# A change to a kernel

A Trainium2 kernel in Tile for eight cores. Each change is traced through the code before it is run; then its result is given, and at the end why.

## The inputs

From the reference program:

~~~python
D_MODEL = 1024
BATCH = 1
SEQ = 256
DEPTH = 2
N_MIXERS = 2
N_A_LAYERS = (DEPTH + 1) // 2
N_B_LAYERS = DEPTH // 2
HGRN_EXPAND = 128
HGRN_HEADS = D_MODEL // HGRN_EXPAND
HGRN_FDIM = HGRN_HEADS * HGRN_EXPAND
HGRN_IDIM = D_MODEL // HGRN_HEADS
HGRN_CHUNK = 64
ATTN_HEADS = 8
ATTN_HEAD_DIM = D_MODEL // ATTN_HEADS
MOBA_BLOCK = 256
MOBA_TOPK = 3
MOBA_QCHUNK = 32
REL_BUCKETS = 32
REL_MAX_DISTANCE = 1024
D_FF = -(-(8 * D_MODEL) // (3 * 256)) * 256
RMS_EPS = 1e-6
kernel_name = "hgrn2_moba_interleaved_hybrid"
_drawn_inputs = setup_float32
def setup_float32(seed: int = 0) -> dict:
    key = jax.random.key(0)
    ks = jax.random.split(key, 14)
    nrm = lambda k, shape, fan_in: jax.random.normal(k, shape, jnp.float32) * (fan_in ** -0.5)
    gain = lambda k, shape: 1.0 + 0.02 * jax.random.normal(k, shape, jnp.float32)
    return {
        "x": jax.random.normal(ks[0], (BATCH, SEQ, D_MODEL), jnp.float32),
        "norm_mix": gain(ks[1], (DEPTH, D_MODEL)),
        "norm_ffn": gain(ks[2], (DEPTH, D_MODEL)),
        "hgrn_w_in": nrm(ks[3], (N_A_LAYERS, D_MODEL, 2 * HGRN_FDIM + 2 * D_MODEL), D_MODEL),
        "hgrn_lb_logits": 1.0 + 0.1 * jax.random.normal(ks[4], (N_A_LAYERS + 1, HGRN_FDIM), jnp.float32),
        "hgrn_out_norm": gain(ks[5], (N_A_LAYERS, D_MODEL)),
        "hgrn_w_out": nrm(ks[6], (N_A_LAYERS, D_MODEL, D_MODEL), D_MODEL),
        "moba_w_in": nrm(ks[7], (N_B_LAYERS, D_MODEL, 3 * D_MODEL), D_MODEL),
        "moba_w_out": nrm(ks[8], (N_B_LAYERS, D_MODEL, D_MODEL), D_MODEL),
        "rel_bias_table": 0.5 * jax.random.normal(ks[9], (REL_BUCKETS, ATTN_HEADS), jnp.float32),
        "ffn_w13": nrm(ks[10], (DEPTH, D_MODEL, 2 * D_FF), D_MODEL),
        "ffn_w2": nrm(ks[11], (DEPTH, D_FF, D_MODEL), D_FF),
        "final_norm": gain(ks[12], (D_MODEL,)),
    }
def setup_float32(seed=0):
    import zlib
    import numpy as np
    out = dict(_drawn_inputs(seed))
    spreads = {}
    factors = {'norm_mix': 3.82,
     'norm_ffn': 2.915,
     'hgrn_lb_logits': 6.041,
     'hgrn_out_norm': 4.554,
     'final_norm': 2.883}
    for name, (base, spread) in spreads.items():
        noise = np.random.default_rng([zlib.crc32(name.encode()), seed]).standard_normal(out[name].shape)
        drawn = base * np.exp(spread * noise) if base else spread * noise
        out[name] = __import__('jax').numpy.asarray(drawn.astype(out[name].dtype))
    for name, factor in factors.items():
        out[name] = (out[name] * factor).astype(out[name].dtype)
    return out
def setup_inputs():
    return {k: jnp.asarray(v).astype(jnp.bfloat16) for k, v in setup_float32(0).items()}
~~~

## The kernel

This version passes the check below.

~~~python
import numpy as np
import ml_dtypes
import concourse.bass as bass
from concourse import mybir
from concourse.masks import make_identity
AXES = ("core_a", "core_b", "hbm")
BF = mybir.dt.bfloat16
F32 = mybir.dt.float32
F16 = mybir.dt.float16
ET = mybir.EngineType
AF = mybir.ActivationFunctionType
ALU = mybir.AluOpType
AX = mybir.AxisListType
EPS = 1e-6
GROUPS = [list(range(8))]
BUCKET_STARTS = list(range(17)) + [21, 27, 35, 46, 59, 77, 99, 128, 166, 216]
def input_shard_spec():
    return {
        "hgrn_lb_logits": (None, AXES),
        "hgrn_out_norm": (None, AXES),
        "hgrn_w_out": (None, None, AXES),
        "moba_w_out": (None, None, AXES),
        "rel_bias_table": (None, AXES),
        "ffn_w2": (None, AXES, None),
        "final_norm": (AXES,),
    }
LEVELS = (16, 8, 4, 2, 1, 32, 64)
def _level_mats():
    p = np.arange(128)[:, None]
    t = np.arange(128)[None, :]
    u = p <= t
    decay = []
    for hs in LEVELS:
        mid = (t // (2 * hs)) * (2 * hs) + hs
        decay.append(u != (p < mid))
    decay += [~u, u]
    blk = p // 32 == np.arange(4)[None, :]
    q, j = p % 32, np.arange(32)[None, :]
    masks = [q == j]
    for hs in LEVELS[:5]:
        start = (j // (2 * hs)) * (2 * hs)
        masks.append((j >= start + hs) & (q < start + hs) & (q >= start))
    return np.concatenate(decay, axis=1), blk, np.concatenate(masks, axis=1)
def _buckets():
    hot = np.zeros((33, 384), np.float32)
    for j in range(383):
        dist = j - 127
        if dist < 0:
            hot[32, j] = -1e30
        else:
            b = max(i for i, s in enumerate(BUCKET_STARTS) if s <= dist)
            hot[b, j] = 1.0
    return hot
def kernel(tc, ins, outs):
    nc = tc.nc
    out = outs[0]
    bf = ml_dtypes.bfloat16
    decay, blk, masks = _level_mats()
    c_anti = nc.inline_tensor(np.eye(128)[::-1].astype(bf), name="c_anti")
    c_gm = nc.inline_tensor(decay.astype(bf), name="c_gm")
    c_blk = nc.inline_tensor(blk.astype(bf), name="c_blk")
    c_mask = nc.inline_tensor(masks.astype(bf), name="c_mask")
    c_hot = nc.inline_tensor(_buckets().astype(bf), name="c_hot")
    rrow = nc.dram_tensor("rrow", [1, 384], BF)
    with (
        nc.allow_low_precision(reason="16-bit activations"),
        tc.sbuf_pool(name="const", bufs=1) as cp,
        tc.sbuf_pool(name="act", bufs=2) as ap_,
        tc.psum_pool(name="ps", bufs=1) as pp,
        tc.manual_schedule(engines={ET.PE, ET.Activation, ET.DVE, ET.SP, ET.Pool}),
    ):
        held = []
        banks = [pp.tile([128, 512], F32, name=f"bank{i}") for i in range(8)]
        wps = banks.pop()
        def psum(dt=F32, hold=False):
            t = banks.pop(0)
            (held if hold else banks).append(t)
            return t[:] if dt == F32 else t[:].bitcast(dt)
        V, S, G, T = nc.vector, nc.scalar, nc.gpsimd, nc.tensor
        wz = cp.tile([128, 512], BF, name="wz")
        V.memset(wz[:], 0.0)
        def warm(n):
            for _ in range(n):
                T.matmul(wps[:], wz[:, 0:128], wz[:], start=True, stop=True)
        x = ins["x"]
        x_tok = [cp.tile([128, 1024], BF, name=f"x_tok{h}") for h in range(2)]
        ident = cp.tile([128, 128], BF, name="ident")
        rows_a = cp.tile([16, 128], BF, name="rows_a")
        rows_b = cp.tile([19, 128], BF, name="rows_b")
        lbrow = cp.tile([128, 2, 128], BF, name="lbrow")
        S.dma_start(out=rows_a[:], in_=ins["norm_mix"].rearrange("l (k p) -> (l k) p", p=128))
        nc.sync.dma_start(out=x_tok[0][:], in_=x[0, 0:128, :])
        pid = nc.sync.partition_id()
        S.dma_start(out=x_tok[1][:], in_=x[0, 128:256, :])
        blk = cp.tile([128, 4], BF, name="blk")
        lowi, lows = (cp.tile([128, 9], mybir.dt.int32, name=n) for n in ("lowi", "lows"))
        low = cp.tile([128, 9], F32, name="low")
        G.iota(lowi[:], [[0, 9]], channel_multiplier=1)
        make_identity(nc, ident[:])
        G.dma_start(out=lbrow[:], in_=ins["hgrn_lb_logits"][:, :].partition_broadcast(128))
        G.dma_start(out=blk[:], in_=c_blk[:])
        for l, hs in enumerate((128,) + LEVELS + (128,)):
            V.memset(lows[:, l:l + 1], hs.bit_length() - 1)
        V.tensor_tensor(lowi[:], lowi[:], lows[:], ALU.logical_shift_right)
        V.tensor_scalar(lowi[:], lowi[:], 1, None, ALU.bitwise_and)
        V.tensor_scalar(low[:], lowi[:], 1.0, None, ALU.subtract)
        S.preload_act_table_set("natural_log_exp_and_others")
        win = cp.tile([128, 4, 8, 128], BF, name="win")
        wv = ins["hgrn_w_in"][0].rearrange("(k p) (j c) -> p k j c", p=128, j=4)
        def load_win(j):
            nc.sync.dma_start(out=win[:, j], in_=wv[:, :, j, bass.ds(pid * 128, 128)])
        load_win(1)
        load_win(0)
        gm = cp.tile([128, 9, 128], BF, name="gm")
        gmv = c_gm[:].rearrange("p (l t) -> p l t", l=9)
        nc.sync.dma_start(out=gm[:, 0:5], in_=gmv[:, 0:5])
        nc.sync.dma_start(out=gm[:, 5:9], in_=gmv[:, 5:9])
        load_win(3)
        load_win(2)
        mask = cp.tile([128, 6, 32], BF, name="mask")
        nc.sync.dma_start(out=mask[:], in_=c_mask[:].rearrange("p (l t) -> p l t", l=6))
        nc.sync.dma_start(out=rows_b[0:16, :], in_=ins["norm_ffn"].rearrange("l (k p) -> (l k) p", p=128))
        nc.sync.dma_start(out=rows_b[16:17, :], in_=ins["hgrn_out_norm"][:, :])
        nc.sync.dma_start(out=rows_b[17:19, :], in_=ins["hgrn_lb_logits"][:, :])
        xo = cp.tile([128, 2, 128], BF, name="xo")
        nc.sync.dma_start(out=xo[:], in_=x[0].rearrange("(h t) c -> t h c", h=2)[:, :, bass.ds(pid * 128, 128)])
        wo = [cp.tile([128, 8, 128], BF, name=f"wo{i}") for i in range(2)]
        nc.sync.dma_start(out=wo[0][:], in_=ins["hgrn_w_out"][0].rearrange("(k p) c -> p k c", p=128))
        w13 = [cp.tile([128, 8, 2, 352], BF, name=f"w13_{i}") for i in range(2)]
        w2 = [cp.tile([128, 3, 1024], BF, name=f"w2_{i}") for i in range(2)]
        wm = cp.tile([128, 8, 3, 128], BF, name="wm")
        def load_w13(i):
            v = ins["ffn_w13"][i].rearrange("(k p) (j c) -> p k j c", p=128, j=2)
            for kk in range(4):
                for j in range(2):
                    nc.sync.dma_start(out=w13[i][:, kk * 2:kk * 2 + 2, j, :],
                                      in_=v[:, kk * 2:kk * 2 + 2, j, bass.ds(pid * 352, 352)])
        def load_w2a(i):
            nc.sync.dma_start(out=w2[i][:, 0:2, :], in_=ins["ffn_w2"][i, 0:256, :].rearrange("(a p) c -> p a c", p=128))
        def load_w2b(i):
            nc.sync.dma_start(out=w2[i][0:96, 2, :], in_=ins["ffn_w2"][i, 256:352, :])
        rel = cp.tile([33, 1], BF, name="rel")
        V.memset(rel[32:33, :], 1.0)
        hot = cp.tile([33, 384], BF, name="hot")
        nc.sync.dma_start(out=hot[:], in_=c_hot[:])
        nc.sync.dma_start(out=rel[0:32, :], in_=ins["rel_bias_table"][:, :])
        load_w13(0)
        anti = cp.tile([128, 128], BF, name="anti")
        fgain = cp.tile([128, 128], BF, name="fgain")
        ones = cp.tile([128, 1], BF, name="ones")
        V.memset(ones[:], 1.0 / 1024)
        mhalf = cp.tile([128, 1], F32, name="mhalf")
        V.memset(mhalf[:], -0.5)
        epsc = cp.tile([128, 1], F32, name="epsc")
        V.memset(epsc[:], EPS)
        identf = cp.tile([128, 128], F32, name="identf")
        V.tensor_copy(identf[:], ident[:])
        ident16 = cp.tile([128, 128], F16, name="ident16")
        V.tensor_copy(ident16[:], ident[:])
        nm = cp.tile([128, 9, 128], BF, name="nm")
        for l in range(9):
            V.tensor_scalar(nm[:, l], ident[:], low[:, l:l + 1], None, ALU.mult)
        rect = [cp.tile([128, 128], F16, name=f"rect{h}") for h in range(2)]
        for h in range(2):
            G.memset(rect[h][:], 0.0)
        pw = cp.tile([128, 1], F32, name="pw")
        G.tensor_tensor(pw[:], epsc[:], mhalf[:], ALU.pow)
        warm(6)
        xT = cp.tile([128, 8, 256], F16, name="xT")
        rsx = [cp.tile([128, 1], F32, name=f"rsx{h}") for h in range(2)]
        pst = [[psum(BF) for q in range(2)] for h in range(2)]
        cola = cp.tile([128, 16], F32, name="cola")
        for h in range(2):
            for k in range(8):
                T.transpose(pst[h][k // 4][:, (k % 4) * 128:(k % 4 + 1) * 128], x_tok[h][:, k * 128:(k + 1) * 128], ident[:])
                if h == 0 and k == 3:
                    psc = psum(BF)
                    T.transpose(psc[:, 0:16], rows_a[:], ident[0:16, 0:16])
                    V.tensor_copy(cola[:], psc[:, 0:16])
        HS = [slice(0, 128), slice(128, 256)]
        def xevac(h, q):
            V.tensor_tensor(
                xT[:, q * 4:(q + 1) * 4, HS[h]],
                pst[h][q][:, 0:512].rearrange("p (k t) -> p k t", k=4),
                cola[:, q * 4:(q + 1) * 4].unsqueeze(2).to_broadcast([128, 4, 128]), ALU.mult)
        lbd, lbu, sp, lbb = (cp.tile([128, 128], F32, name=n) for n in ("lbd", "lbu", "sp", "lbb"))
        G.tensor_tensor(lbd[:], lbrow[:, 0, :], lbrow[:, 1, :], ALU.subtract)
        G.tensor_scalar(lbd[:], lbd[:], -41.0, 40.0, ALU.max, ALU.min)
        xevac(0, 0)
        xevac(0, 1)
        junk, ss, ls = [], [], []
        for h in range(2):
            junk.append(ap_.tile([128, 1024], BF, name="junk"))
            ss.append(ap_.tile([128, 1], F32, name="ss"))
            ls.append(ap_.tile([128, 1], F32, name="ls"))
        def xsq(h):
            S.activation(junk[h][:], x_tok[h][:], AF.Square, accum_out=ss[h][:])
        def xln(h):
            S.activation(ls[h][:], ss[h][:], AF.Ln, scale=1.0 / 1024, bias=epsc[:])
        def xex(h):
            S.activation(rsx[h][:], ls[h][:], AF.Exp, scale=-0.5)
        xsq(0)
        xln(0)
        xsq(1)
        xex(0)
        S.activation(lbu[:], lbd[:], AF.Exp)
        xln(1)
        S.activation(sp[:], lbu[:], AF.Ln, bias=1.0)
        xex(1)
        G.tensor_tensor(lbd[:], lbd[:], sp[:], ALU.subtract)
        S.activation(lbb[:], lbd[:], AF.Exp)
        def rstd_of(dst, src, scale):
            tmp = ap_.tile([128, 1], F32, name="rtmp")
            V.tensor_scalar(tmp[:], src, scale, EPS, ALU.mult, ALU.add)
            G.tensor_tensor(dst, tmp[:], mhalf[:], ALU.pow)
        def row_mm(psr, col):
            T.matmul(psr, col.to_broadcast([128, 128]), identf[:], start=True, stop=True)
        def buf(name, n, dt=BF):
            return [cp.tile([128, 8, n], dt, name=f"{name}{h}") for h in range(2)]
        r_o = buf("r_o", 65, F32)
        r_h = [buf(f"r_h{i}", 128) for i in range(3)]
        r_f = [buf(f"r_f{i}", 128) for i in range(2)]
        r_a = buf("r_a", 128)
        r_out = buf("r_out", 65, F32)
        allbufs = [t[:] for b in (r_o, *r_h, *r_f, r_a, r_out) for t in b]
        with tc.collective(replica_groups=GROUPS, shared_outs=allbufs, sems=16) as cc:
            sems = list(cc.sems)
            def gather(dst, src):
                s = sems.pop(0)
                n = cc.remote_dma_broadcast_einops(dst[:], src[:], remote_sem=s, repeat="R p f -> S p R f")
                cc.wait_inc(s, n, acquire=[dst[:]])
            def a2a(dst, src):
                s = sems.pop(0)
                n = cc.remote_dma_broadcast_einops(dst[:], src[:], remote_sem=s, rearrange="R p S f -> S p R f")
                cc.wait_inc(s, n, acquire=[dst[:]])
            def gate_load(t):
                G.memset(t, 0.0)
            def tiles(nm, dt=F32):
                return [cp.tile([128, 128], dt, name=f"{nm}{h}") for h in range(2)]
            zc, ez, lez, l1, l2, n1 = (tiles(n) for n in ("zc", "ez", "lez", "l1", "l2", "n1"))
            g, nl = tiles("g", F16), tiles("nl", F16)
            psf = [psum(), psum()]
            def fproj(h):
                for k in range(8):
                    T.matmul(psf[h][:, 0:128], xT[:, k, HS[h]], win[:, 1, k, :], start=k == 0, stop=k == 7)
            def zclip(h):
                V.tensor_scalar(zc[h][:], psf[h][:, 0:128], rsx[h][:], -80.0, ALU.mult, ALU.max)
            def n1add(h):
                G.tensor_scalar(n1[h][:], zc[h][:], 87.0, None, ALU.min)
                G.tensor_tensor(n1[h][:], n1[h][:], sp[:], ALU.add)
            def nladd(h):
                G.tensor_tensor(nl[h][:], n1[h][:], l1[h][:], ALU.add)
            def lezmul(h):
                V.tensor_tensor(lez[h][:], ez[h][:], lbb[:], ALU.mult)
            def gsub(h):
                V.tensor_tensor(g[h][:], l2[h][:], l1[h][:], ALU.subtract)
            fproj(0)
            warm(2)
            xevac(1, 0)
            zclip(0)
            n1add(0)
            xevac(1, 1)
            S.activation(ez[0][:], zc[0][:], AF.Exp, scale=-1.0)
            S.activation(l1[0][:], ez[0][:], AF.Ln, bias=1.0)
            fproj(1)
            psr = psum()
            rbx = cp.tile([128, 256], F32, name="rbx")
            for h in range(2):
                row_mm(psr[:, HS[h]], rsx[h][:])
            psq = psum()
            for k in range(8):
                T.matmul(psq[:, 0:256], win[:, 0, k, :], xT[:, k, :], start=k == 0, stop=k == 7)
            nladd(0)
            lezmul(0)
            zclip(1)
            n1add(1)
            S.activation(l2[0][:], lez[0][:], AF.Ln, bias=1.0)
            S.activation(ez[1][:], zc[1][:], AF.Exp, scale=-1.0)
            gsub(0)
            lezmul(1)
            S.activation(l1[1][:], ez[1][:], AF.Ln, bias=1.0)
            S.activation(l2[1][:], lez[1][:], AF.Ln, bias=1.0)
            S.copy(rbx[:], psr[:, 0:256])
            nladd(1)
            gsub(1)
            pe_e = {}
            e = [cp.tile([128, 9, 128], F16, name=f"e{h}") for h in range(2)]
            qx = [cp.tile([128, 9, 128], F16, name=f"qx{h}") for h in range(2)]
            def expmm(h, b):
                ps = psum()
                if b < 2:
                    T.matmul(ps[:, 0:384], nl[h][:], nm[:, b * 3:b * 3 + 3], start=True, stop=False)
                    if b == 0:
                        T.matmul(ps[:, 128:384], g[h][:], gm[:, 0:2], start=False, stop=True)
                    else:
                        T.matmul(ps[:, 0:384], g[h][:], gm[:, 2:5], start=False, stop=True)
                elif h == 0:
                    T.matmul(ps[:, 0:384], nl[h][:], nm[:, 6:9], start=True, stop=False)
                    T.matmul(ps[:, 0:384], g[h][:], gm[:, 5:8], start=False, stop=True)
                else:
                    T.matmul(ps[:, 256:384], g[h][:], gm[:, 8], start=True, stop=False)
                    T.matmul(ps[:, 0:256], nl[h][:], nm[:, 6:8], start=False, stop=False)
                    T.matmul(ps[:, 0:256], g[h][:], gm[:, 5:7], start=False, stop=True)
                pe_e[h, b] = ps
            def expact(h, b):
                S.activation(e[h][:, b * 3:b * 3 + 3, :], pe_e[h, b][:, 0:384].rearrange("p (l t) -> p l t", l=3), AF.Exp)
            def sig_pre(ps, nm):
                raw = cp.tile([128, 256], F32, name=f"raw{nm}")
                V.tensor_tensor(raw[:], ps[:, 0:256], rbx[:], ALU.mult)
                c = cp.tile([128, 256], F32, name=f"clp{nm}")
                V.tensor_scalar(c[:], raw[:], -80.0, None, ALU.max)
                return raw, c
            def sig_act(c):
                for h in range(2):
                    S.activation(c[:, HS[h]], c[:, HS[h]], AF.Exp, scale=-1.0)
                for h in range(2):
                    S.activation(c[:, HS[h]], c[:, HS[h]], AF.Ln, bias=1.0)
                for h in range(2):
                    S.activation(c[:, HS[h]], c[:, HS[h]], AF.Exp, scale=-1.0)
            warm(2)
            for b in range(3):
                expmm(0, b)
            raw, sg = sig_pre(psq, "q")
            psg = psum()
            for k in range(8):
                T.matmul(psg[:, 0:256], win[:, 3, k, :], xT[:, k, :], start=k == 0, stop=k == 7)
            expact(0, 0)
            sig_act(sg)
            expact(0, 1)
            expact(0, 2)
            def qmul(h):
                V.tensor_tensor(qx[h][:, 0, :], raw[:, HS[h]], sg[:, HS[h]], ALU.mult)
            def qxmul(h):
                V.tensor_tensor(qx[h][:, 1:8 + h], e[h][:, 1:8 + h], qx[h][:, 0:1, :].to_broadcast([128, 7 + h, 128]), ALU.mult)
            qmul(0)
            qxmul(0)
            rawg, sog = sig_pre(psg, "g")
            qmul(1)
            it = cp.tile([128, 2, 128], F16, name="it")
            psi = psum()
            for h in range(2):
                for k in range(8):
                    T.matmul(psi[:, HS[h]], xT[:, k, HS[h]], win[:, 2, k, :], start=k == 0, stop=k == 7)
            for h in range(2):
                S.activation(it[:, h], psi[:, HS[h]], AF.Copy, scale=rsx[h][:])
            sig_act(sog)
            def colb_():
                psc = psum(BF)
                T.transpose(psc[:, 0:19], rows_b[:], ident[0:19, 0:19])
                c = cp.tile([128, 19], F32, name="colb")
                V.tensor_copy(c[:], psc[:, 0:19])
                return c
            R64, R32 = slice(192, 256), slice(256, 288)
            pscore = [None, None]
            pm = [cp.tile([128, 6, 32], F16, name=f"pm{h}") for h in range(2)]
            red = [cp.tile([128, 32], F16, name=f"red{h}") for h in range(2)]
            dia = [cp.tile([128, 4, 32], F16, name=f"dia{h}") for h in range(2)]
            def score(h):
                ps = pscore[h] = psum()
                for l in range(6):
                    for b in range(4):
                        bs = slice(b * 32, b * 32 + 32)
                        T.matmul(ps[bs, l * 32:l * 32 + 32], e[h][:, l, bs], qx[h][:, l, bs], start=True, stop=True,
                                 tile_position=(0, b * 32))
                T.matmul(ps[0:64, R64], e[h][:, 7, 0:64], qx[h][:, 7, 64:128], start=True, stop=True, tile_position=(0, 0))
                for b in (0, 64):
                    T.matmul(ps[b:b + 32, R32], e[h][:, 6, b:b + 32], qx[h][:, 6, b + 32:b + 64], start=True, stop=True,
                             tile_position=(0, b))
            def smask(h):
                V.tensor_tensor(pm[h][:], pscore[h][:, 0:192].rearrange("p (l t) -> p l t", l=6), mask[:], ALU.mult)
                V.tensor_reduce(red[h][:], pm[h][:].rearrange("p l t -> p t l"), AX.X, ALU.add)
                V.tensor_tensor(dia[h][:], red[h][:].unsqueeze(1).to_broadcast([128, 4, 32]),
                                blk[:].unsqueeze(2).to_broadcast([128, 4, 32]), ALU.mult)
            def srect(h):
                S.copy(rect[h][0:64, 64:128], pscore[h][0:64, R64])
                for b in (0, 64):
                    S.copy(rect[h][b:b + 32, b + 32:b + 64], pscore[h][b:b + 32, R32])
            def pv(h):
                po = psum()
                if h == 1:
                    T.matmul(po[:, 0:128], it[:, 0], sx[:], start=True, stop=False)
                T.matmul(po[:, 0:128], it[:, h], rect[h][:], start=h == 0, stop=False)
                T.matmul(po[:, 0:128], it[:, h], dia[h][:], start=False, stop=True)
                return po
            def omsg(h, po):
                tsl = slice(h * 128, (h + 1) * 128)
                o2 = ap_.tile([128, 128], BF, name="o2")
                S.activation(o2[:], po[:, 0:128], AF.Square)
                msg = ap_.tile([128, 65], F32, name="msg")
                V.scalar_tensor_tensor(msg[:, 0:64].bitcast(BF), po[:, 0:128], colb[:, 16:17], sog[:, tsl], ALU.mult, ALU.mult)
                ps1 = psum()
                T.matmul(ps1[:, 0:1], o2[:], ones[:], start=True, stop=True)
                S.copy(msg[:, 64:65], ps1[:, 0:1])
                gather(r_o[h], msg)
            def fold(w, col, ks, act_ks=()):
                for k in ks:
                    V.tensor_scalar(w[:, k].bitcast(F16), w[:, k], col[:, k:k + 1], None, ALU.mult)
                for k in act_ks:
                    S.activation(w[:, k].bitcast(F16), w[:, k], AF.Copy, scale=col[:, k:k + 1])
            def wout_mm(h):
                ps = psum()
                for k in range(8):
                    T.matmul(ps[:, 0:128], wo[0][:, k, :], r_o[h][:, k, 0:64].bitcast(BF), start=k == 0, stop=k == 7)
                return ps
            def wout_sq(h):
                ss = ap_.tile([128, 1], F32, name="ss8")
                V.tensor_reduce(ss[:], r_o[h][:, :, 64:65], AX.XY, ALU.add)
                rs = ap_.tile([128, 1], F32, name="rs1")
                S.activation(rs[:], ss[:], AF.Ln, bias=epsc[:])
                S.activation(rs[:], rs[:], AF.Exp, scale=-0.5)
                return rs
            score(0)
            smask(0)
            srect(0)
            for b in range(3):
                expmm(1, b)
            for b in range(3):
                expact(1, b)
            colb = colb_()
            po0 = pv(0)
            qxmul(1)
            omsg(0, po0)
            gate_load(w2[0][:, 0, 0:1])
            load_w2a(0)
            psx = psum()
            T.matmul(psx[:, 0:128], e[0][:, 8, :], qx[1][:, 8, :], start=True, stop=True)
            score(1)
            sx = cp.tile([128, 128], F16, name="sx")
            S.copy(sx[:], psx[:, 0:128])
            srect(1)
            smask(1)
            res = [cp.tile([128, 128], F32, name=f"res{h}") for h in range(2)]
            psx2 = psum(BF)
            for h in range(2):
                T.transpose(psx2[:, h * 128:(h + 1) * 128], xo[:, h, :], ident[:])
            for h in range(2):
                S.copy(res[h][:], psx2[:, h * 128:(h + 1) * 128])
            fold(w13[0], colb[:, 0:8], (), (0,))
            po1 = pv(1)
            pw0 = wout_mm(0)
            rs0 = wout_sq(0)
            omsg(1, po1)
            mv = ins["moba_w_in"][0].rearrange("(k p) (j c) -> p k j c", p=128, j=3)
            def load_wm(j):
                for k in range(8):
                    gate_load(wm[:, k, j, 0:1])
                nc.sync.dma_start(out=wm[:, :, j, :], in_=mv[:, :, j, bass.ds(pid * 128, 128)])
            late = []
            def flush():
                while late:
                    late.pop(0)()
            def own_update(h, ps_src, dst_gather, now=True):
                hb = ap_.tile([128, 128], BF, name="hb")
                V.tensor_tensor(hb[:], ps_src, res[h][:], ALU.add)
                gather(dst_gather, hb)
                late.append(lambda: V.tensor_tensor(res[h][:], ps_src, res[h][:], ALU.add))
                if now:
                    flush()
            def wout_row(rs):
                psr = psum()
                row_mm(psr[:, 0:128], rs[:])
                return psr
            def wout_cp(ps):
                y = ap_.tile([128, 128], F32, name="y")
                S.copy(y[:], ps[:, 0:128])
                return y
            def wout_y(h, y, psr):
                V.tensor_tensor(y[:], psr[:, 0:128], y[:], ALU.mult)
                own_update(h, y[:], r_h[0][h], False)
            rb0 = wout_row(rs0)
            y0 = wout_cp(pw0)
            fold(w13[0], colb[:, 0:8], (2,), (1,))
            warm(4)
            wout_y(0, y0, rb0)
            rs1 = wout_sq(1)
            fold(w13[0], colb[:, 0:8], (3, 4, 5, 7))
            pw1 = wout_mm(1)
            rb1 = wout_row(rs1)
            y1 = wout_cp(pw1)
            fold(w13[0], colb[:, 0:8], (), (6,))
            warm(2)
            wout_y(1, y1, rb1)
            gate_load(w2[0][0:96, 2, 0:1])
            load_w2b(0)
            for j in range(3):
                load_wm(j)
            nc.sync.dma_start(out=anti[:], in_=c_anti[:])
            nc.sync.dma_start(out=fgain[:], in_=ins["final_norm"][:].partition_broadcast(128))
            hank = cp.tile([128, 2, 128], BF, name="hank")
            def hankel():
                psb = psum()
                T.matmul(psb[0:1, 0:384], rel[:], hot[:], start=True, stop=True)
                rsb = cp.tile([1, 384], BF, name="rsb")
                S.copy(rsb[:], psb[0:1, 0:384])
                nc.sync.dma_start(out=rrow[:, :], in_=rsb[:])
                for b in range(2):
                    nc.sync.dma_start(out=hank[:, b, :], in_=bass.AP(rrow, b * 128, [[1, 128], [1, 128]]))
            def norm_sq(hT):
                sqt = ap_.tile([128, 8, 128], BF, name="sqt")
                S.activation(sqt[:, 0:4], hT[:, 0:4], AF.Square)
                V.tensor_tensor(sqt[:, 4:8], hT[:, 4:8], hT[:, 4:8], ALU.mult)
                return sqt
            def norm_rs(sqt, psn):
                for k in (4, 5, 6, 7, 0, 1, 2, 3):
                    T.matmul(psn[:, 0:1], sqt[:, k, :], ones[:], start=k == 4, stop=k == 3)
                rc = ap_.tile([128, 1], F32, name="rc")
                rstd_of(rc[:], psn[:, 0:1], 1.0)
                return rc
            def norm_row(psn, rc):
                row_mm(psn[:, 128:256], rc[:])
                rb = ap_.tile([128, 128], F32, name="rb")
                S.copy(rb[:], psn[:, 128:256])
                return rb
            class Gate:
                def __init__(self, i, h):
                    self.i, self.h, self.hT, self.ps, self.gu, self.th = i, h, r_h[2 * i][h], {}, {}, {}
                    self.hid = ap_.tile([128, 3, 128], BF, name="hid")
                def sq(self):
                    self.sqt = norm_sq(self.hT)
                def mm(self, b):
                    c = slice(b * 128, min(352, b * 128 + 128))
                    m = c.stop - c.start
                    ps = psum()
                    for j in range(2):
                        for k in range(8):
                            T.matmul(ps[0:m, j * 128:(j + 1) * 128], w13[self.i][:, k, j, c].bitcast(F16), self.hT[:, k, :],
                                     start=k == 0, stop=k == 7)
                    self.ps[b] = ps
                def rs(self):
                    self.psn = psum()
                    self.rc = norm_rs(self.sqt, self.psn)
                def row(self):
                    self.rb = norm_row(self.psn, self.rc)
                def scale(self, b):
                    ps, m = self.ps[b], 96 if b == 2 else 128
                    gu = self.gu[b] = ap_.tile([128, 2, 128], F32, name=f"gu{b}")
                    V.tensor_tensor(gu[0:m], ps[0:m, 0:256].rearrange("p (j t) -> p j t", j=2),
                                    self.rb[0:m].unsqueeze(1).to_broadcast([m, 2, 128]), ALU.mult)
                    self.th[b] = ap_.tile([128, 128], F32, name=f"th{b}")
                    S.activation(self.th[b][0:m], gu[0:m, 0], AF.Tanh, scale=0.5)
                def prod(self, b):
                    m, gu = 96 if b == 2 else 128, self.gu[b]
                    V.scalar_tensor_tensor(gu[0:m, 1], gu[0:m, 0], 0.5, gu[0:m, 1], ALU.mult, ALU.mult)
                def fin(self, b):
                    m, gu = 96 if b == 2 else 128, self.gu[b]
                    V.scalar_tensor_tensor(self.hid[0:m, b], self.th[b][0:m], 1.0, gu[0:m, 1], ALU.add, ALU.mult)
            def ffn(i, mid=None, pre=None):
                A, B = Gate(i, 0), Gate(i, 1)
                A.mm(0)
                A.sq()
                flush()
                if pre:
                    pre()
                A.rs()
                A.mm(1)
                A.row()
                A.scale(0)
                B.sq()
                A.mm(2)
                A.prod(0)
                A.scale(1)
                A.fin(0)
                A.prod(1)
                B.mm(0)
                B.rs()
                A.scale(2)
                A.fin(1)
                A.prod(2)
                A.fin(2)
                B.mm(1)
                B.row()
                B.mm(2)
                B.scale(0)
                B.scale(1)
                B.prod(0)
                B.scale(2)
                B.fin(0)
                B.prod(1)
                B.prod(2)
                B.fin(1)
                B.fin(2)
                ffn_w2(i, 0, A.hid)
                if mid:
                    mid()
                ffn_w2(i, 1, B.hid)
            def ffn_w2(i, h, hid):
                part = ap_.tile([128, 8, 128], BF, name="part")
                for q in range(4):
                    ps = psum()
                    for c in range(2):
                        cc_ = q * 2 + c
                        for b in range(3):
                            m = 96 if b == 2 else 128
                            T.matmul(ps[:, c * 128:(c + 1) * 128], w2[i][0:m, b, cc_ * 128:(cc_ + 1) * 128], hid[0:m, b, :],
                                     start=b == 0, stop=b == 2)
                    v = ps[:, 0:256].rearrange("p (c t) -> p c t", c=2)
                    S.copy(part[:, q * 2:q * 2 + 2, :], v)
                a2a(r_f[i][h], part)
            def ffn_sum(h):
                ps = psum()
                for k in range(8):
                    T.matmul(ps[:, 0:128], ident[:], r_f[0][h][:, k, :], start=k == 0, stop=k == 7)
                own_update(h, ps[:, 0:128], r_h[1][h])
            hankel()
            def pre():
                S.preload_act_table_set("exp_and_others")
            ffn(0, lambda: fold(wm, cola[:, 8:16], range(8)), pre)
            ffn_sum(0)
            warm(1)
            ffn_sum(1)
            warm(1)
            for kk in range(4):
                for j in range(2):
                    gate_load(w13[1][:, kk * 2, j, 0:1])
            load_w13(1)
            gate_load(wo[1][:, 0, 0:1])
            nc.sync.dma_start(out=wo[1][:], in_=ins["moba_w_out"][0].rearrange("(k p) c -> p k c", p=128))
            kTm = cp.tile([128, 256], BF, name="kTm")
            class Attn:
                def __init__(self, h):
                    self.h, self.hT, self.n = h, r_h[1][h], (h + 1) * 128
                    self.vm = cp.tile([128, 128], F16, name=f"vm{h}")
                def bias(self):
                    self.pl, n = psum(hold=True), self.n
                    if self.h == 1:
                        T.matmul(self.pl[:, 0:128], hank[:, 1, :], anti[:], start=True, stop=False)
                    T.matmul(self.pl[:, n - 128:n], hank[:, 0, :], anti[:], start=self.h == 0, stop=False)
                def sq(self):
                    self.sqt = norm_sq(self.hT)
                def qk_mm(self, js):
                    if 0 in js:
                        self.pqk = psum()
                    for j in js:
                        for k in range(8):
                            T.matmul(self.pqk[:, j * 128:(j + 1) * 128], wm[:, k, j].bitcast(F16), self.hT[:, k, :], start=k == 0, stop=k == 7)
                def rs(self):
                    self.psn = psum()
                    self.rc = norm_rs(self.sqt, self.psn)
                def v_mm(self):
                    self.pv = psum()
                    for k in range(8):
                        T.matmul(self.pv[:, 0:128], self.hT[:, k, :], wm[:, k, 2].bitcast(F16), start=k == 0, stop=k == 7)
                def row(self):
                    self.rb = norm_row(self.psn, self.rc)
                def qkv(self):
                    tsl = slice(self.h * 128, (self.h + 1) * 128)
                    self.qm = ap_.tile([128, 128], BF, name="qm")
                    V.scalar_tensor_tensor(self.qm[:], self.pqk[:, 0:128], 128 ** -0.5, self.rb[:], ALU.mult, ALU.mult)
                    V.tensor_tensor(kTm[:, tsl], self.pqk[:, 128:256], self.rb[:], ALU.mult)
                    S.activation(self.vm[:], self.pv[:, 0:128], AF.Copy, scale=self.rc[:])
                def scores(self):
                    n = self.n
                    if self.h == 1:
                        T.matmul(self.pl[:, 0:128], self.qm[:], kTm[:, 0:128], start=False, stop=False)
                    T.matmul(self.pl[:, n - 128:n], self.qm[:], kTm[:, n - 128:n], start=False, stop=True)
                def softmax(self):
                    n = self.n
                    mx = ap_.tile([128, 1], F32, name="mx")
                    V.reduce_max(mx[:], self.pl[:, 0:n], AX.X, negate=True)
                    self.pe = ap_.tile([128, 256], F16, name="pe")
                    self.sm = ap_.tile([128, 1], F32, name="sme")
                    S.activation(self.pe[:, 0:n], self.pl[:, 0:n], AF.Exp, bias=mx[:], accum_out=self.sm[:])
                def norm(self):
                    ri = ap_.tile([128, 1], F32, name="ri")
                    V.reciprocal(ri[:], self.sm[:])
                    self.dg = ap_.tile([128, 128], F16, name="dg")
                    V.tensor_scalar(self.dg[:], ident16[:], ri[:], None, ALU.mult)
                def trans(self):
                    self.pt = psum()
                    for b in range(self.h + 1):
                        T.matmul(self.pt[:, b * 128:(b + 1) * 128], self.pe[:, b * 128:(b + 1) * 128], self.dg[:], start=True, stop=True)
                def pcopy(self):
                    self.pts = ap_.tile([128, 256], F16, name="pts")
                    V.tensor_copy(self.pts[:, 0:self.n], self.pt[:, 0:self.n])
                def pv_mm(self, vms):
                    self.po = psum()
                    for b in range(self.h + 1):
                        T.matmul(self.po[:, 0:128], vms[b][:], self.pts[:, b * 128:(b + 1) * 128], start=b == 0, stop=b == self.h)
                def send(self):
                    om = ap_.tile([128, 128], BF, name="om")
                    V.tensor_copy(om[:], self.po[:, 0:128])
                    gather(r_a[self.h], om)
            def wout1_mm(h):
                ps = psum()
                for k in range(8):
                    T.matmul(ps[:, 0:128], wo[1][:, k, :], r_a[h][:, k, :], start=k == 0, stop=k == 7)
                return ps
            A, B = Attn(0), Attn(1)
            vms = [A.vm, B.vm]
            A.bias()
            B.bias()
            A.sq()
            A.qk_mm((0,))
            A.rs()
            A.qk_mm((1,))
            A.v_mm()
            B.sq()
            A.row()
            B.rs()
            B.qk_mm((0,))
            A.qkv()
            A.scores()
            A.softmax()
            B.row()
            B.qk_mm((1,))
            B.v_mm()
            A.norm()
            A.trans()
            B.qkv()
            B.scores()
            A.pcopy()
            A.pv_mm(vms)
            B.softmax()
            A.send()
            warm(3)
            flush()
            B.norm()
            B.trans()
            banks.extend(held)
            warm(1)
            B.pcopy()
            B.pv_mm(vms)
            pw0 = wout1_mm(0)
            B.send()
            fold(w13[1], colb[:, 8:16], (4,), (0, 1, 2, 3))
            own_update(0, pw0[:, 0:128], r_h[2][0])
            fold(w13[1], colb[:, 8:16], (5, 6, 7))
            warm(2)
            pw1 = wout1_mm(1)
            own_update(1, pw1[:, 0:128], r_h[2][1])
            warm(2)
            for t in (w2[1][:, 0, 0:1], w2[1][0:96, 2, 0:1]):
                gate_load(t)
            load_w2a(1)
            load_w2b(1)
            ffn(1)
            S.preload_act_table_set("natural_log_exp_and_others")
            for h in range(2):
                ps = psum()
                T.matmul(ps[:, 0:128], res[h][:], identf[:], start=True, stop=False)
                for k in range(8):
                    T.matmul(ps[:, 0:128], r_f[1][h][:, k, :], ident[:], start=False, stop=k == 7)
                msg = ap_.tile([128, 65], F32, name="msgf")
                junk = ap_.tile([128, 128], F32, name="junkf")
                S.activation(junk[:], ps[:, 0:128], AF.Square, accum_out=msg[:, 64:65])
                V.tensor_tensor(msg[:, 0:64].bitcast(BF), ps[:, 0:128], fgain[:], ALU.mult)
                gather(r_out[h], msg)
                if h == 0:
                    warm(1)
            rs = []
            for h in range(2):
                ss = ap_.tile([128, 1], F32, name="ss8")
                V.tensor_reduce(ss[:], r_out[h][:, :, 64:65], AX.XY, ALU.add)
                rs.append(ap_.tile([128, 1], F32, name=f"rsf{h}"))
                S.activation(rs[h][:], ss[:], AF.Ln, scale=1.0 / 1024, bias=epsc[:])
                S.activation(rs[h][:], rs[h][:], AF.Exp, scale=-0.5)
            for h in range(2):
                ot = ap_.tile([128, 8, 128], BF, name="ot")
                V.tensor_scalar(ot[:], r_out[h][:, :, 0:64].bitcast(BF), rs[h][:], None, ALU.mult)
                nc.sync.dma_start(out=out[0, h * 128:(h + 1) * 128, :], in_=ot[:])
~~~

## The check

Each version is built for the chip and then run in the instruction-level simulator with its race detector on. The run must end, and the outputs must be finite and agree with the reference within bounds. A version can fail by a data race, a semaphore race, a deadlock, NaN or inf, wrong values, a read of memory that it has not written, or a refusal by the build. The simulator fills memory that was never written with NaN and refuses most reads of bytes that still belong to an earlier tile. Tile gives a tile its slot at its first write; tiles of one tag take their slots in the order in which the code first writes them, while other ready work may be reordered; a deadlock over slots is found when the kernel is built.

## Change 1, to the kernel above

~~~diff
--- before.py
+++ after.py
@@ -165,7 +165,7 @@
             G.memset(rect[h][:], 0.0)
         pw = cp.tile([128, 1], F32, name="pw")
         G.tensor_tensor(pw[:], epsc[:], mhalf[:], ALU.pow)
-        warm(6)
+        warm(5)
         xT = cp.tile([128, 8, 256], F16, name="xT")
         rsx = [cp.tile([128, 1], F32, name=f"rsx{h}") for h in range(2)]
         pst = [[psum(BF) for q in range(2)] for h in range(2)]
@@ -208,7 +208,6 @@
         S.activation(sp[:], lbu[:], AF.Ln, bias=1.0)
         xex(1)
         G.tensor_tensor(lbd[:], lbd[:], sp[:], ALU.subtract)
-        S.activation(lbb[:], lbd[:], AF.Exp)
         def rstd_of(dst, src, scale):
             tmp = ap_.tile([128, 1], F32, name="rtmp")
             V.tensor_scalar(tmp[:], src, scale, EPS, ALU.mult, ALU.add)
@@ -246,43 +245,63 @@
             def zclip(h):
                 V.tensor_scalar(zc[h][:], psf[h][:, 0:128], rsx[h][:], -80.0, ALU.mult, ALU.max)
             def n1add(h):
-                G.tensor_scalar(n1[h][:], zc[h][:], 87.0, None, ALU.min)
-                G.tensor_tensor(n1[h][:], n1[h][:], sp[:], ALU.add)
+                V.scalar_tensor_tensor(n1[h][:], zc[h][:], 87.0, sp[:], ALU.min, ALU.add)
             def nladd(h):
                 G.tensor_tensor(nl[h][:], n1[h][:], l1[h][:], ALU.add)
             def lezmul(h):
                 V.tensor_tensor(lez[h][:], ez[h][:], lbb[:], ALU.mult)
             def gsub(h):
                 V.tensor_tensor(g[h][:], l2[h][:], l1[h][:], ALU.subtract)
-            fproj(0)
-            warm(2)
-            xevac(1, 0)
-            zclip(0)
-            n1add(0)
-            xevac(1, 1)
-            S.activation(ez[0][:], zc[0][:], AF.Exp, scale=-1.0)
-            S.activation(l1[0][:], ez[0][:], AF.Ln, bias=1.0)
-            fproj(1)
             psr = psum()
             rbx = cp.tile([128, 256], F32, name="rbx")
+            psq = [psum(), psum()]
+            def qproj(h):
+                for k in range(8):
+                    T.matmul(psq[h][:, 0:128], win[:, 0, k, :], xT[:, k, HS[h]], start=k == 0, stop=k == 7)
+            def clip(src, nm, h, raw, c):
+                V.tensor_tensor(raw[:, HS[h]], src, rbx[:, HS[h]], ALU.mult)
+                V.tensor_scalar(c[:, HS[h]], raw[:, HS[h]], -80.0, None, ALU.max)
+            raw, sg, rawg, sog = (cp.tile([128, 256], F32, name=n) for n in ("raw", "sg", "rawg", "sog"))
+            def sig1(h):
+                S.activation(sg[:, HS[h]], sg[:, HS[h]], AF.Exp, scale=-1.0)
+            def sig2(h):
+                S.activation(sg[:, HS[h]], sg[:, HS[h]], AF.Ln, bias=1.0)
+            def sig3(h):
+                S.activation(sg[:, HS[h]], sg[:, HS[h]], AF.Exp, scale=-1.0)
+            xevac(1, 0)
+            fproj(0)
+            warm(1)
             for h in range(2):
                 row_mm(psr[:, HS[h]], rsx[h][:])
-            psq = psum()
-            for k in range(8):
-                T.matmul(psq[:, 0:256], win[:, 0, k, :], xT[:, k, :], start=k == 0, stop=k == 7)
+            zclip(0)
+            xevac(1, 1)
+            for k in range(4):
+                T.matmul(psf[1][:, 0:128], xT[:, k, HS[1]], win[:, 1, k, :], start=k == 0, stop=False)
+            qproj(0)
+            for k in range(4, 8):
+                T.matmul(psf[1][:, 0:128], xT[:, k, HS[1]], win[:, 1, k, :], start=False, stop=k == 7)
+            qproj(1)
+            n1add(0)
+            S.activation(ez[0][:], zc[0][:], AF.Exp, scale=-1.0)
+            S.activation(lbb[:], lbd[:], AF.Exp)
+            S.activation(l1[0][:], ez[0][:], AF.Ln, bias=1.0)
             nladd(0)
             lezmul(0)
             zclip(1)
-            n1add(1)
+            S.copy(rbx[:], psr[:, 0:256])
             S.activation(l2[0][:], lez[0][:], AF.Ln, bias=1.0)
             S.activation(ez[1][:], zc[1][:], AF.Exp, scale=-1.0)
             gsub(0)
             lezmul(1)
+            n1add(1)
+            clip(psq[0][:, 0:128], "q", 0, raw, sg)
             S.activation(l1[1][:], ez[1][:], AF.Ln, bias=1.0)
+            sig1(0)
             S.activation(l2[1][:], lez[1][:], AF.Ln, bias=1.0)
-            S.copy(rbx[:], psr[:, 0:256])
+            sig2(0)
             nladd(1)
             gsub(1)
+            clip(psq[1][:, 0:128], "q", 1, raw, sg)
             pe_e = {}
             e = [cp.tile([128, 9, 128], F16, name=f"e{h}") for h in range(2)]
             qx = [cp.tile([128, 9, 128], F16, name=f"qx{h}") for h in range(2)]
@@ -304,46 +323,24 @@
                 pe_e[h, b] = ps
             def expact(h, b):
                 S.activation(e[h][:, b * 3:b * 3 + 3, :], pe_e[h, b][:, 0:384].rearrange("p (l t) -> p l t", l=3), AF.Exp)
-            def sig_pre(ps, nm):
-                raw = cp.tile([128, 256], F32, name=f"raw{nm}")
-                V.tensor_tensor(raw[:], ps[:, 0:256], rbx[:], ALU.mult)
-                c = cp.tile([128, 256], F32, name=f"clp{nm}")
-                V.tensor_scalar(c[:], raw[:], -80.0, None, ALU.max)
-                return raw, c
-            def sig_act(c):
-                for h in range(2):
-                    S.activation(c[:, HS[h]], c[:, HS[h]], AF.Exp, scale=-1.0)
-                for h in range(2):
-                    S.activation(c[:, HS[h]], c[:, HS[h]], AF.Ln, bias=1.0)
-                for h in range(2):
-                    S.activation(c[:, HS[h]], c[:, HS[h]], AF.Exp, scale=-1.0)
-            warm(2)
             for b in range(3):
                 expmm(0, b)
-            raw, sg = sig_pre(psq, "q")
+            expact(0, 0)
+            sig3(0)
+            sig1(1)
+            expact(0, 1)
+            sig2(1)
+            expact(0, 2)
+            sig3(1)
+            for b in range(3):
+                expmm(1, b)
             psg = psum()
             for k in range(8):
                 T.matmul(psg[:, 0:256], win[:, 3, k, :], xT[:, k, :], start=k == 0, stop=k == 7)
-            expact(0, 0)
-            sig_act(sg)
-            expact(0, 1)
-            expact(0, 2)
             def qmul(h):
                 V.tensor_tensor(qx[h][:, 0, :], raw[:, HS[h]], sg[:, HS[h]], ALU.mult)
-            def qxmul(h):
-                V.tensor_tensor(qx[h][:, 1:8 + h], e[h][:, 1:8 + h], qx[h][:, 0:1, :].to_broadcast([128, 7 + h, 128]), ALU.mult)
-            qmul(0)
-            qxmul(0)
-            rawg, sog = sig_pre(psg, "g")
-            qmul(1)
-            it = cp.tile([128, 2, 128], F16, name="it")
-            psi = psum()
-            for h in range(2):
-                for k in range(8):
-                    T.matmul(psi[:, HS[h]], xT[:, k, HS[h]], win[:, 2, k, :], start=k == 0, stop=k == 7)
-            for h in range(2):
-                S.activation(it[:, h], psi[:, HS[h]], AF.Copy, scale=rsx[h][:])
-            sig_act(sog)
+            def qxmul(h, lo, hi):
+                V.tensor_tensor(qx[h][:, lo:hi], e[h][:, lo:hi], qx[h][:, 0:1, :].to_broadcast([128, hi - lo, 128]), ALU.mult)
             def colb_():
                 psc = psum(BF)
                 T.transpose(psc[:, 0:19], rows_b[:], ident[0:19, 0:19])
@@ -409,17 +406,33 @@
                 S.activation(rs[:], ss[:], AF.Ln, bias=epsc[:])
                 S.activation(rs[:], rs[:], AF.Exp, scale=-0.5)
                 return rs
+            qmul(0)
+            qxmul(0, 1, 6)
+            qxmul(0, 6, 8)
+            qmul(1)
+            for h in range(2):
+                clip(psg[:, HS[h]], "g", h, rawg, sog)
             score(0)
+            it = cp.tile([128, 2, 128], F16, name="it")
+            psi = psum()
+            for h in range(2):
+                for k in range(8):
+                    T.matmul(psi[:, HS[h]], xT[:, k, HS[h]], win[:, 2, k, :], start=k == 0, stop=k == 7)
+            S.activation(sog[:], sog[:], AF.Exp, scale=-1.0)
             smask(0)
             srect(0)
-            for b in range(3):
-                expmm(1, b)
-            for b in range(3):
-                expact(1, b)
+            expact(1, 0)
+            S.activation(it[:, 0], psi[:, HS[0]], AF.Copy, scale=rsx[0][:])
+            G.tensor_scalar(sog[:], sog[:], 1.0, None, ALU.add)
+            expact(1, 1)
             colb = colb_()
+            V.reciprocal(sog[:], sog[:])
             po0 = pv(0)
-            qxmul(1)
+            S.activation(it[:, 1], psi[:, HS[1]], AF.Copy, scale=rsx[1][:])
             omsg(0, po0)
+            expact(1, 2)
+            qxmul(1, 1, 6)
+            qxmul(1, 6, 9)
             gate_load(w2[0][:, 0, 0:1])
             load_w2a(0)
             psx = psum()
~~~

### Trace

1. The diff in order.
   - `warm(6)` becomes `warm(5)`; only `wps` is touched.
   - The Exp that writes `lbb` moves from the prologue to after `ez[0]`.
   - `n1add` changes from two Pool instructions to one VectorE `scalar_tensor_tensor`.
   - `psq` becomes two banks, allocated with `psr` ahead of `fproj(0)`.
   - `fproj(1)` is unrolled into k 0..3 and k 4..7 on `psf[1]`, with `qproj(0)` between.
   - `sig_pre`/`sig_act` become `clip`, `sig1`, `sig2`, `sig3` over const tiles `raw, sg, rawg, sog`.
   - `expmm(1, b)` moves before `psg`.
   - `qxmul` takes `lo, hi`.
   - `it`, `psi`, `expact(1, b)` and `it[:, 1]` move around `score(0)`, `pv(0)` and `omsg(0)`.
   - The gate sigmoid becomes Exp, Pool add 1, VectorE `reciprocal`.

2. PSUM rotation. `banks.pop()` takes bank 7 for `wps`; `psum()` rotates banks 0..6. Allocation order: `pst` 0, 1, 2, 3; `psc` 4; `psf` 5, 6; `psr` 0; `psq` 1, 2; `expmm(0)` 3, 4, 5; `expmm(1)` 6, 0, 1; `psg` 2; `score(0)` 3; `psi` 4; `colb_` 5; `po0` 6; `ps1` 0; `psx` 1; `score(1)` 2; `psx2` 3; `po1` 4; `pw0` 5; second `ps1` 6; `rb0` 0; `pw1` 1.

3. Does any bank get a new writer, in code order, before the old tenant's last reader?
   - Banks 0 and 1 were read by `xevac(0, 0)` and `xevac(0, 1)` before `row_mm` and `qproj(0)`.
   - Bank 2 is read by `xevac(1, 0)` before `qproj(1)`; bank 3 by `xevac(1, 1)` before `expmm(0, 0)`.
   - Banks 5 and 6 are read by `zclip(0)` and `zclip(1)` before `expmm(0, 2)` and `expmm(1, 0)`.
   - Bank 0 is read by `S.copy(rbx[:], psr[:, 0:256])` before `expmm(1, 1)`.
   - Banks 1 and 2 are read by the two q clips before `expmm(1, 2)` and `psg`.
   
   The early half closes.

4. The later half is tighter, because `expact(1, b)` is spread out. `po0` takes bank 6, whose reader `expact(1, 0)` stands above `po0 = pv(0)`. `ps1` in `omsg(0, po0)` takes bank 0, read by `expact(1, 1)` above it. `psx` takes bank 1, read by `expact(1, 2)`, which comes after `omsg(0, po0)` but before `psx = psum()`. `score(1)` takes bank 2, read by the g clips. `po1` takes bank 4, read last by the `it[:, 1]` copy before `omsg(0, po0)`. Every tenant is consumed first. After this point allocations rotate FIFO in unchanged relative order, so the one extra allocation changes no reuse distance, the held banks included.

5. Interleaved accumulation: could `qproj(0)` clear the partial sum in `psf[1]`? `psf[1]` is bank 6, started at k=0, left open after k=3, resumed at k=4 with `start=False`. `qproj(0)` starts in bank 1. The Trainium skill's PSUM page says a `first_mm` clears bits only over its own 2 KiB bank, so bank 6 keeps its bits and the last four matmuls add. `qproj(1)` writes bank 2 only after k=7. For `psr` and `psi`, each column half is a complete group; a later start leaves the first half's data.

6. Operands of the split projection. k 0..3 reads `xT[:, 0:4, 128:256]`, written by `xevac(1, 0)` above. k 4..7 reads `xT[:, 4:8, 128:256]`, written by `xevac(1, 1)` above the first half. `fproj(0)` and `qproj(0)` need only h=0, from `xevac(0, ·)`. `row_mm` reads `rsx[0]` and `rsx[1]`, produced by `xex(0)` and `xex(1)`. All written.

7. `lbb`: is it read early? `lezmul(0)` is its first reader and comes after `S.activation(lbb[:], lbd[:], AF.Exp)`. `lbd` has its Pool subtract earlier still, and nothing rewrites it between. The value is unchanged.

8. `n1add`: the new line gives `(zc min 87.0) + sp`, equal to the two Pool lines. Both tensor inputs are SBUF tiles starting at partition 0, so no different-quadrant pair arises. `n1[0]` precedes `nladd(0)`; `n1[1]` precedes `nladd(1)`. Closed.

9. q sigmoid. `clip(psq[0]…)` reads `rbx`, copied above it; one operand is PSUM, within the single-PSUM-input limit. For h=0: clip, `sig1`, `sig2`, `sig3`, then `qmul(0)`. For h=1: clip before `sig1(1)`, then `sig2(1)`, `sig3(1)`, then `qmul(1)`. The column halves are disjoint. At the floor, exp(80) is about 5.5e34, finite in fp32.

10. Gate sigmoid. Both g clips fill `sog[:, 0:128]` and `sog[:, 128:256]` before the full-width Exp. Pool adds 1.0 to an SBUF tile, which it may access. `V.reciprocal` then gives 1/(1+exp(-z)); at the floor about 1.8e-35, a normal fp32 value. `omsg(0)` reads `sog` after the reciprocal. Could the three-engine in-place chain race? Each link is a read-after-write on one tile, for which Tile emits the semaphore. `rawg` has no other reader, as before.

11. Level ranges. h=0: `qxmul` covers 1..5 and 6..7; `score(0)` reads qx levels 0..7, with level 0 from `qmul(0)`. h=1: 1..5 and 6..8 after `expact(1, 2)`; `score(1)` reads 0..7 and `psx` reads level 8. `e[0][:, 8]` comes from `expact(0, 2)`. No level is missing or unwritten.

12. `expmm(1, b)` is moved up: its inputs `nl[1]` and `g[1]` come from `nladd(1)` and `gsub(1)`, both earlier. `pv(0)` reads `it[:, 0]`, written above it; `pv(1)` reads both halves and `sx`, all earlier.

13. Queue cycles: ScalarE's sog Exp waits on the VectorE clips, these wait on `psg`, which sits before `score(0)` on TensorE. `pv(0)` waits on `smask(0)`, `srect(0)` and `it[:, 0]`, none of which waits on `pv(0)`. Every edge points backwards in code, so no cycle forms. The gather sequence and its semaphores keep their order.

14. Names: the removed `sig_pre` and `sig_act` have no remaining callers, and no one-argument `qxmul` call is left. The four const tiles have distinct names and replace four of equal size, so space is unchanged.

15. Weighing: no fault remains. The riskiest new access is `po0` and `ps1` reusing banks 6 and 0 while the `expact(1, ·)` instructions are spread out; it is closed by `expact(1, 0)` and `expact(1, 1)` standing above `po0 = pv(0)`. The forecast is a pass.

Verdict before the run: it passes the check (chance of passing: 93 in 100).

### Result

The version passed the check.

## Why change 1 passed

A near version read memory that it had not written, or went out of bounds:

~~~text
concourse.bass_interp.WorkerFailure: Worker process crashed during simulation: 1 (exit code 1), 2 (exit code 1), 3 (exit code 1), 4 (exit code 1), 5 (exit code 1), 6 (exit code 1), 7 (exit code 1), 8 (exit code 1)
Worker 1 raised RuntimeError: Attempt to read data for sbuf tensor xT_219 (id: 41) accessed memory that's uninitialized
(The other workers' errors are in this exception's `raised`, and on stderr.)
~~~

From that version to this one:

~~~diff
--- before.py
+++ after.py
@@ -269,8 +269,11 @@
             def sig3(h):
                 S.activation(sg[:, HS[h]], sg[:, HS[h]], AF.Exp, scale=-1.0)
+            xevac(1, 0)
             fproj(0)
             warm(1)
             for h in range(2):
                 row_mm(psr[:, HS[h]], rsx[h][:])
+            zclip(0)
+            xevac(1, 1)
             for k in range(4):
                 T.matmul(psf[1][:, 0:128], xT[:, k, HS[1]], win[:, 1, k, :], start=k == 0, stop=False)
@@ -279,7 +282,4 @@
                 T.matmul(psf[1][:, 0:128], xT[:, k, HS[1]], win[:, 1, k, :], start=False, stop=k == 7)
             qproj(1)
-            xevac(1, 0)
-            zclip(0)
-            xevac(1, 1)
             n1add(0)
             S.activation(ez[0][:], zc[0][:], AF.Exp, scale=-1.0)
~~~

The riskiest place is the unrolled forget projection of the second token half. The matmuls into `psf[1]` now surround `qproj(0)` and read `xT[:, k, HS[1]]`, which only `xevac(1, 0)` (k 0 to 3) and `xevac(1, 1)` (k 4 to 7) write. In the passing version both stand above the first of those matmuls, so each read depends on a write already traced.

The near version printed both below `qproj(1)`. Its `psf[1]` matmuls and `qproj(1)` were traced before any writer of columns 128 to 256. Tile derives dependencies from the traced access history, so those evacuations could only become later writes; no semaphore could make the matmuls wait for them. The near version built; all eight workers then crashed, and the one error printed, worker 1's, is a read of uninitialized `xT_219`. The message names the tensor and no instruction; the reader is likely the k=0 matmul into `psf[1]`. The deciding rule comes from the code's order together with the message.

Splitting the group around `qproj(0)` is sound: `psf[1]` is bank 6 and `psq[0]` bank 1, and the Trainium skill's PSUM page limits what `first_mm` clears to its own 2 KiB bank. The bank reuse also holds, since every tenant's last reader precedes the next writer.

On a chip. No chip run of this version is shown, and a pass in the simulator leaves that open.

The trace in hindsight. Step 6 decided the case: it matched k 0..3 to `xevac(1, 0)` and k 4..7 to `xevac(1, 1)`, both above the first matmul that reads them, which is what the near version lacked. Step 15 ranks the reuse of banks 6 and 0 as riskiest instead, though the near run broke at the access that step 6 closes. Recounting the seven-bank rotation gives the same numbers, from `pst` in 0 to 3 through `pw1` in 1. The run settles for the simulator the bank reuse of steps 3 and 4, the interleaved accumulation of step 5 and the in-place `sog` chain of step 10. No step rested on left-out lines.

To carry over. When a change hoists or splits matmuls over a tile written in column parts, check for each k range and token half that its evacuation is printed above the first read, because Tile orders a read only after writes already traced.
